# Two-sequence block: Fourier mixing, spatial gating, convolutional gated feed-forward

A Trainium2 kernel in Tile, and a series of changes to it. Each change is traced through the code, then its result is given.

The kernel queues nearly all of its work with `at(slot, order, fn, ...)`, so slots and orders give the sequence in which instructions are written. Large products run as seven-product block schemes (`Step`, with right operands held in a `Stage`); each fp32 operand is split into a float32r high and low part and multiplied in three passes on tensor. Mix stages combine Fourier and gating terms per pair of token tiles, `Up` computes the first feed-forward product with a three-tap convolution and a gate, and `Down` accumulates the second product over three groups of K tiles through `c_d`. Working tiles share tag "u" (43 slots of 1,024 columns), tag "h" (14 slots of 512 columns) and eight PSUM banks. Tile supplies the semaphores and hands out slots at first writes; a tile's slot returns after its last reader.

## The inputs

The reference program's inputs, by name, type and shape:

~~~text
x_prompt: float32 [1, 2048, 1024]
x_sample: float32 [1, 1024, 1024]
pre_mix_norm: float32 [1, 1024]
w_in: float32 [1, 1024, 1536]
sgu_norm: float32 [1, 4, 128]
w_spatial: float32 [1, 4, 128, 128]
b_spatial: float32 [1, 4, 128]
w_out: float32 [1, 1024, 1024]
post_mix_norm: float32 [1, 1024]
pre_ffn_norm: float32 [1, 1024]
w_up: float32 [1, 1024, 5632]
conv_w: float32 [1, 3, 5632]
conv_b: float32 [1, 5632]
w_down: float32 [1, 2816, 1024]
post_ffn_norm: float32 [1, 1024]
~~~

## The kernel

This version passes the check below. Parts that the changes do not touch are left out, as marked.

~~~python
import math
from collections import defaultdict
from contextlib import ExitStack
import numpy as np
import concourse.bass as bass
import concourse.tile as tile
from concourse import mybir
from concourse._compat import with_exitstack
F32 = mybir.dt.float32
F32R = mybir.dt.float32r
I32 = mybir.dt.int32
AF = mybir.ActivationFunctionType
ALU = mybir.AluOpType
D = 1024
FF = 2816
NFT = FF // 128
EPS = 1e-6
NT = 3072
SEQS = (2048, 1024)
TOK0 = (0, 2048)
def _tiles(b, par, kt):
    if b == 0:
        return 4 * par + kt, 8 + 4 * par + kt
    return 16 + 4 * par + kt, 16 + 4 * par + 2 + kt
@with_exitstack
def tile_trunk(
    ctx: ExitStack,
    tc: tile.TileContext,
    xT, xc, x_po, g_pre, wfT, wuv, rdft, g_sgu, wsT, b_sp,
    w1p, w2p, w1q, w2q, wg, g_pm, g_pf, w_up, cw, cb, wd, g_po,
    tab0, tab1, pm, ident, jrev, y,
):
    nc = tc.nc
    U = ctx.enter_context(tc.tile_pool(name="u", bufs=43))
    H = ctx.enter_context(tc.tile_pool(name="h", bufs=14))
    C = ctx.enter_context(tc.tile_pool(name="c", bufs=1))
    S = ctx.enter_context(tc.tile_pool(name="s", bufs=3))
    def unit(name, dt=F32, shape=(128, 1024)):
        return U.tile(list(shape), dt, tag="u", name=name)
    def half(name, dt=F32, shape=(128, 512)):
        return H.tile(list(shape), dt, tag="h", name=name)
    consts = []
    def const(name, src, shape):
        t = C.tile(list(shape), F32, name=name, tag=name)
        consts.append((t, src))
        return t
    def const_load():
        for t, src in consts:
            nc.sync.dma_start(t, src)
        consts.clear()
# ... lines 51 to 53 left out
    xo_d = tc.dram_tile([3, 7, 128, 4, 512], F32, name="xo_d")
    wo_d = tc.dram_tile([4, NFT // 2, 128, 512], F32, name="wo_d")
    g_d = tc.dram_tile([128, NFT, NT], F32, name="g_d")
    c_d = tc.dram_tile([24, 128, 2, 512], F32, name="c_d")
    ws_d = tc.dram_tile([NFT, 4, 128, 512], F32, name="ws_d")
    gpre = const("gpre", g_pre, [128, 8])
    idt = const("idt", ident, [128, 128])
    jt = const("jt", jrev, [128, 128])
    gpf = const("gpf", g_pf, [128, 8])
    bsp = const("bsp", b_sp, [128, 4])
    cwt = const("cwt", cw, [128, 2 * NFT, 3])
    cbt = const("cbt", cb, [128, 2 * NFT])
    vec = nc.vector
    power = C.tile([128, 8], F32, name="power")
    nc.gpsimd.memset(power, -0.5)
    class Rsqrt:
        def __init__(self, ss, k, n, name, out=None):
            v = S.tile([128, k], F32, tag=f"nv{k}", name=f"{name}_v")
            self.y = S.tile([128, k], F32, tag=f"ny{k}", name=f"{name}_y") if out is None else out
            nc.gpsimd.tensor_scalar(v, ss, 1.0 / n, EPS, op0=ALU.mult, op1=ALU.add)
            nc.gpsimd.tensor_tensor(self.y, v, power[:, :k], op=ALU.pow)
        def col(self, i):
            return self.y[:, i : i + 1]
    def split(src, h, l, eng=None):
        nc.scalar.copy(h, src)
        (eng or vec).tensor_tensor(l, src, h.bitcast(F32), op=ALU.subtract)
    def split_scaled(src, col, h, l):
        nc.scalar.mul(h, src, col)
        vec.scalar_tensor_tensor(l, src, col, h.bitcast(F32), op0=ALU.mult, op1=ALU.subtract)
    PS = ctx.enter_context(tc.tile_pool(name="ps", bufs=8, space=bass.MemoryType.PSUM))
    def bank(name):
        return PS.tile([128, 512], F32, tag="b", name=name)
    events = defaultdict(list)
    LOAD, PREP, MM, OUT, STORE = range(5)
    def at(slot, order, fn, *args):
        events[slot].append((order, len(events[slot]), fn, args))
    B11, B21, T4, T2, T3, T1, B22 = range(7)
    def right_sums(t1, b11, b12, b21, b22, last=True):
        nc.gpsimd.tensor_tensor(t1, b12, b11, op=ALU.subtract)
        nc.gpsimd.tensor_tensor(b12, b22, b12, op=ALU.subtract)
        nc.gpsimd.tensor_tensor(b11, b12, b11, op=ALU.add)
        if last:
            nc.gpsimd.tensor_tensor(b21, b11, b21, op=ALU.subtract)
    class Stage:
        def __init__(self, name, n, srcs):
            self.name, self.n, self.srcs = name, n, srcs
            self.raw, self.op = {}, [None] * 7
        def load(self, j, parts=(0, 2)):
            for a in parts:
                m = min(2, self.n - a)
                if m > 0:
                    r = unit(f"sr{self.name}{j}{a}", F32, (128, 2, 512))
                    self.srcs(j, a, m, r)
                    self.raw.setdefault(j, []).extend(r[:, i] for i in range(m))
        def prep(self, j, ks=range(4)):
            for k in ks:
                if k >= self.n:
                    return
                r = self.raw[j][k]
                t = unit(f"so{self.name}{j}{k}", F32R, (128, 2, 512))
                nc.scalar.copy(t[:, 0], r)
                eng = vec if k % 2 == 0 or self.name == 'x0' and j in (B11, T2) else nc.gpsimd
                eng.tensor_tensor(t[:, 1], r, t[:, 0].bitcast(F32), op=ALU.subtract)
                self.raw[j][k] = None
                self.op[j] = (self.op[j] or []) + [t]
    class Step:
        POOL = ()
        ORDER = tuple(range(7))
        LEAD = 2
        CHAIN = ()
        def __init__(self, stage, nm):
            self.stage, self.nm, self.n = stage, nm, stage.n
            self.w, self.p = {}, {}
        def load(self):
            self.raw = [unit(f"ra{i}{self.nm}", F32, (128, 8, 128))[:, : 2 * self.n] for i in range(2)]
            self.fetch()
        def sums(self):
            n = self.n
            a11, a12 = self.raw[0][:, :n], self.raw[0][:, n:]
            a21, a22 = self.raw[1][:, :n], self.raw[1][:, n:]
            s1, s2, s3, s4 = (half(f"s{i}{self.nm}", F32, (128, 4, 128))[:, :n] for i in range(4))
            nc.gpsimd.tensor_tensor(s1, a21, a22, op=ALU.add)
            nc.gpsimd.tensor_tensor(s2, s1, a11, op=ALU.subtract)
            nc.gpsimd.tensor_tensor(s3, a11, a21, op=ALU.subtract)
            nc.gpsimd.tensor_tensor(s4, a12, s2, op=ALU.subtract)
            self.left = [a11, a12, a22, s2, s3, s1, s4]
        def prep(self, j):
# ... lines 141 to 145 left out
            t = unit(f"w{j}{self.nm}", F32R, (128, 2, 4, 128))[:, :, : self.n]
            split(src, t[:, 0], t[:, 1], nc.gpsimd if j in self.POOL else None)
            self.w[j] = t
        def mm(self, j):
# ... lines 150 to 152 left out
            for k in range(n):
                for a, b in ((0, 0), (0, 1), (1, 0)):
# ... lines 155 to 157 left out
                    )
        def post(self, j):
            p, nm = self.p, self.nm
            if j == 0:
                self.u = half(f"u{nm}")
                nc.scalar.copy(self.u, p[0])
            elif j == 1:
                self.c11 = half(f"c11{nm}")
                vec.tensor_add(self.c11, self.u, p[1])
            elif j == 3:
                vec.tensor_add(self.u, self.u, p[3])
            elif j == 4:
                self.c21 = half(f"c21{nm}")
                vec.tensor_add(self.c21, self.u, p[4])
            elif j == 5:
                self.c22 = half(f"c22{nm}")
                vec.tensor_add(self.c22, self.c21, p[5])
                vec.tensor_sub(self.c21, self.c21, p[2])
                vec.tensor_add(self.u, self.u, p[5])
            elif j == 6:
                vec.tensor_add(self.u, self.u, p[6])
                self.c12 = self.u
        def quads(self, i):
            return (self.c21, self.c22) if i else (self.c11, self.c12)
    def place(s, step, which=None):
        step.s0, step.by = (s, 1) if which is None else (s + which, 2)
    def pos(step, k):
        return step.s0 + min(k, 0) + step.by * min(max(k, 0), 6) + max(k - 6, 0)
    def steps(step, ahead=2):
        at(pos(step, -6), LOAD, step.load)
        at(pos(step, -ahead), PREP - 0.2, step.sums)
        products(step)
    def products(step):
        for i, j in enumerate(step.ORDER):
            at(pos(step, i) - step.LEAD, PREP, step.prep, j)
            at(pos(step, i), MM, step.mm, j)
            at(pos(step, i), OUT, step.post, j)
    def turnover(s, stage, order=tuple(range(7)), lead=6, span=10):
        for n in range(28):
            j, k = order[n // 4], n % 4
            d = s - lead + n * span // 28
            if k % 2 == 0:
                at(d - 3, LOAD, stage.load, j, (k,))
            at(d, PREP + 0.1, stage.prep, j, (k,))
# ... lines 202 to 205 left out
    rall = C.tile([128, 24], F32, name="rall")
# ... lines 207 to 209 left out
    def wft_load(q):
        wft.append(unit(f"wft{q}", F32, (128, 4, 256)))
        nc.sync.dma_start(wft[q], wfT[:, :, q * 256 : q * 256 + 256])
    def ws_load():
        raws["ws"] = half("wsr", F32, (128, 4, 128))
        nc.sync.dma_start(raws["ws"], wsT)
        nc.sync.dma_start(gsg, g_sgu)
    def ws_split():
        split(raws.pop("ws"), wsh, wsl)
# ... lines 219 to 234 left out
    def wf_store():
        for e in range(2):
            for i in range(4):
                nc.sync.dma_start(wf_d[e, i], wf[e][i].bitcast(F32).rearrange("p k n -> p (k n)"))
    def wf_reload(i):
        for e in range(2):
            wf[e][i] = unit(f"wg{e}{i}", F32R, (128, 2, 512))
            nc.sync.dma_start(wf[e][i].bitcast(F32).rearrange("p k n -> p (k n)"), wf_d[e, i])
    stats = {}
    class Stat:
        def __init__(self, pr):
            self.pr, self.xc = pr, []
            stats[pr] = self
        def load(self):
            for j in range(2):
                t = unit(f"xc{self.pr}{j}")
                nc.sync.dma_start(t, xc[2 * self.pr + j])
                self.xc.append(t)
        def scale(self):
            pr = self.pr
            ss = S.tile([128, 2], F32, tag="ss1", name=f"ss1_{pr}")
# ... lines 256 to 258 left out
        def root(self):
            pr = self.pr
            self.r = Rsqrt(self.ss, 2, D, f"r1_{pr}", out=rall[:, 2 * pr : 2 * pr + 2])
    class Fourier:
        def __init__(self, n):
            self.n = n
        def load(self):
            self.xr = unit(f"xT{self.n}")
            nc.sync.dma_start(self.xr, xT[self.n])
        def prep(self):
            self.h, self.l = unit(f"xh{self.n}", F32R), unit(f"xl{self.n}", F32R)
            split(self.xr, self.h, self.l)
# ... lines 271 to 280 left out
        def out(self):
            self.zt = half(f"z{self.n}")
            vec.tensor_scalar(self.zt, self.pz, stats[self.n // 2].r.col(self.n % 2), None, op0=ALU.mult)
        def store(self):
            nc.sync.dma_start(z_d[self.n], self.zt)
# ... lines 286 to 293 left out
        def scale(self, q):
            for k in range(4):
                t = raws["uv", q][k // 2][:, k % 2]
                vec.tensor_scalar(t, t, gpre[:, 4 * (q % 2) + k : 4 * (q % 2) + k + 1], None, op0=ALU.mult)
# ... lines 298 to 303 left out
        def prep_first(self, j):
            q = (B11, B21).index(j)
            self.raw[j] = [t[:, e] for t in raws["uv", q] for e in range(2)]
            self.prep(j)
    class Gate(Step):
        def __init__(self, stage, pr):
            super().__init__(stage, f"g{pr}")
            self.pr = pr
        def fetch(self):
            for i in range(2):
                nc.sync.dma_start(self.raw[i].rearrange("p k n -> p (k n)"), xT[2 * self.pr + i])
        def post(self, j):
            p, v = self.p, vec.tensor_tensor
            if j == 0:
                self.u = half(f"u{self.nm}")
                nc.scalar.copy(self.u, p[0])
            elif j == 1:
                self.v2 = unit(f"v2{self.nm}", F32, (128, 2, 512))
                self.u2 = unit(f"u2{self.nm}", F32, (128, 2, 512))
                v(self.v2[:, 0], self.u, p[1], op=ALU.add)
            elif j == 3:
                v(self.u, self.u, p[3], op=ALU.add)
            elif j == 4:
                v(self.v2[:, 1], self.u, p[4], op=ALU.add)
            elif j == 5:
                v(self.u2[:, 1], self.v2[:, 1], p[5], op=ALU.add)
                v(self.v2[:, 1], self.v2[:, 1], p[2], op=ALU.subtract)
                v(self.u, self.u, p[5], op=ALU.add)
            elif j == 6:
                v(self.u2[:, 0], self.u, p[6], op=ALU.add)
        def gelu(self, t, j):
            nc.scalar.activation(t[:, j], t[:, j], AF.Gelu_apprx_tanh, scale=stats[self.pr].r.col(j))
        def vout(self, j):
            if j == 0:
                self.vs = S.tile([128, 8], F32, tag="vs", name=f"vs{self.nm}")
# ... lines 339 to 345 left out
        def uout(self, j):
            self.gelu(self.u2, j)
        def vscale(self):
            self.rv = Rsqrt(self.vs, 8, 128, f"rv{self.nm}")
# ... lines 350 to 356 left out
        def vsplit(self):
            self.vh = unit(f"vh{self.nm}", F32R, (128, 2, 512))
            self.vl = unit(f"vl{self.nm}", F32R, (128, 2, 512))
            split(self.v2, self.vh, self.vl)
# ... lines 361 to 420 left out
    NB = 12
    SB, SA = NB, NB + 7 * 12
# ... lines 423 to 500 left out
    pmt = C.tile([128, 2], F32R, name="pmt")
    WP, WQ, WG, W4 = [], [], [], []
    def pm_load():
# ... lines 504 to 506 left out
        pmr = S.tile([128, 2], F32, tag="pmr", bufs=1, name="pmr")
        nc.sync.dma_start(pmr, pm)
        vec.tensor_copy(pmt, pmr)
    def wg_load(i):
        raws["g", i] = unit(f"wgr{i}")
        nc.sync.dma_start(raws["g", i], wg[i])
    def wg_split(i):
        h, l = unit(f"wgh{i}", F32R), unit(f"wgl{i}", F32R)
        split(raws.pop(("g", i)), h, l)
        WG.append((h, l, 128))
# ... lines 517 to 534 left out
    def w4_split():
        a, b = raws.pop("4")
        nc.gpsimd.tensor_tensor(a[:96], a[:96], b[:96], op=ALU.add)
        h = unit("w4h", F32R)
        nc.scalar.copy(h[:96], a[:96])
        vec.tensor_sub(h[64:96], a[64:96], h[64:96].bitcast(F32))
        W4.append(h)
    def product(o0, o1, aparts, wparts, first=True, last=True, chain=False):
        n_last = len(aparts) - 1
        for i, ((ah, al), (w_h, w_l, n)) in enumerate(zip(aparts, wparts)):
            for a, w, st, sp in (
                (ah, w_h, first and i == 0, False), (ah, w_l, False, False), (al, w_h, False, last and i == n_last)
            ):
                for c, o in ((0, o0), (1, o1)):
                    nc.tensor.matmul(
                        o, lhsT=a, rhs=w[:n, c * 512 : (c + 1) * 512], start=st, stop=sp, skip_group_check=chain
                    )
    OFFS = (0, 128, 260, 384)
    p4z = [C.tile([128, 96], F32, name=f"p4z{i}") for i in range(2)]
    for t in p4z:
        vec.memset(t, 0.0)
    GROUPS = [(0, 3), (6, 4), (14, 4)]
    KPAIRS = [(k0 + i, k0 + n + i) for k0, n in GROUPS for i in range(n)]
    def wd_load(i):
        ka, kb = KPAIRS[i]
        bs = [half(f"wd{i}{q}") for q in range(4)]
        for q in range(4):
            c = (q % 2) * 512
            nc.sync.dma_start(bs[q], wd[(ka, kb)[q // 2], :, c : c + 512])
        raws["wd", i] = bs
    def wd_sums(i):
        t1 = half(f"wt{i}")
        bs = raws["wd", i]
        right_sums(t1, *bs, False)
        nc.gpsimd.tensor_tensor(bs[2], bs[2], bs[0], op=ALU.subtract)
        bs.append(t1)
    def wd_store(i):
        b11, b12, b21, _, t1 = raws.pop(("wd", i))
        for q, t in enumerate((t1, b11, b12, b21)):
            nc.sync.dma_start(wo_d[q, i], t)
    class Side:
        def __init__(self, b, par):
            self.b, self.par, self.n = b, par, SEQS[b] // 256
            self.zz, self.hl = {}, {}
        def load(self, st):
            zz = unit(f"zz{self.b}{self.par}{st}", F32, (128, 2, 512))
            c0 = (0, 16)[self.b] + st
            nc.sync.dma_start(zz[:, 0], z_d[c0])
            nc.sync.dma_start(zz[:, 1], z_d[c0 + self.n])
            self.zz[st] = zz
        def prep(self, sts):
            for st in sts:
                zz = self.zz[st]
                vec.tensor_tensor(zz[:, 0], zz[:, 0], zz[:, 1], op=(ALU.add, ALU.subtract)[self.par])
            for st in sts:
                hl = unit(f"ehl{self.b}{self.par}{st}", F32R, (128, 2, 512))
                split(self.zz.pop(st)[:, 0], hl[:, 0], hl[:, 1])
                self.hl[st] = (hl[:, 0], hl[:, 1])
    class Mix:
        def __init__(self, i, side, kt):
            self.i, self.side, self.kt = i, side, kt
            self.b, self.par, self.n = side.b, side.par, side.n
            self.nm = f"{self.b}{self.par}{kt}"
            self.tiles = _tiles(self.b, self.par, kt)
            self.special = self.par == 0 and kt == 0
            self.raw, self.th, self.tl = {}, {}, {}
            self.g, self.xr, self.e, self.t1 = {}, {}, {}, {}
        def tload(self, cs):
            t = unit(f"tr{self.nm}{cs}", F32, (128, 8, 128))[:, : self.n]
            nc.sync.dma_start(t, (tab0, tab1)[self.b][cs, self.par, self.kt])
            self.raw[cs] = t
        def tprep(self, cs):
            self.th[cs] = unit(f"th{self.nm}{cs}", F32R, (128, 8, 128))[:, : self.n]
            self.tl[cs] = unit(f"tl{self.nm}{cs}", F32R, (128, 8, 128))[:, : self.n]
            split(self.raw.pop(cs), self.th[cs], self.tl[cs])
# ... lines 610 to 629 left out
        def turn(self):
            self.pT, self.pT4 = bank(f"pT{self.nm}"), bank(f"pT4{self.nm}")
            for q, o in enumerate(OFFS):
                nc.tensor.transpose(self.pT[:, q * 128 : (q + 1) * 128], self.pqs[:, o : o + 128], idt)
            nc.tensor.transpose(self.pT4[:96, 0:128], self.p4, idt)
        def turned(self):
# ... lines 636 to 638 left out
            q4 = S.tile([96, 128], F32R, tag="q4", bufs=2, name=f"q4{self.nm}")
# ... lines 640 to 651 left out
        def even_out(self):
            self.es = unit(f"es{self.nm}", F32, (128, 2, 512))
            for c in range(2):
                nc.scalar.copy(self.es[:, c], self.x[c])
        def odd(self):
            self.o = [bank(f"o{c}{self.nm}") for c in range(2)]
            product(*self.o, self.Q, WQ, chain=True)
# ... lines 659 to 674 left out
        def centre_out(self):
            sc = 1.0 / math.sqrt(SEQS[self.b])
            row = self.row = S.tile([2, 352], F32, tag="row", bufs=1, name=f"row{self.nm}")
# ... lines 678 to 681 left out
        def centre_turn(self):
            pst = self.pst = bank(f"pst{self.nm}")
            for q, (o, w) in enumerate(((0, 128), (128, 128), (256, 96))):
                nc.tensor.transpose(pst[:w, 2 * q : 2 * q + 2], self.row[:, o : o + w], idt[:2, :2])
        def centre_turned(self):
            nm, pst = self.nm, self.pst
            h = S.tile([128, 4], F32R, tag="sph", bufs=1, name=f"sph{nm}")
            l = S.tile([128, 4], F32R, tag="spl", bufs=1, name=f"spl{nm}")
            q4 = S.tile([96, 2], F32R, tag="sq4", bufs=1, name=f"sq4{nm}")
            split(pst[:, 0:4], h, l)
            nc.scalar.copy(q4, pst[:96, 4:6])
            vec.tensor_sub(q4[32:64], pst[32:64, 4:6], q4[32:64].bitcast(F32))
            self.sp = (h, l, q4)
        def centre_mm(self):
            h, l, q4 = self.sp
            self.mid = [bank(f"mid{c}{self.nm}") for c in range(2)]
            mid = [m[:2] for m in self.mid]
            product(*mid, [(h[:, 2 * q : 2 * q + 2], l[:, 2 * q : 2 * q + 2]) for q in range(2)], WP, last=False)
            for c in range(2):
                nc.tensor.matmul(mid[c], lhsT=q4, rhs=W4[0][:96, c * 512 : (c + 1) * 512], start=False, stop=True)
        def load(self):
            for i in range(2):
                t = self.tiles[i]
                gr = half(f"gr{self.nm}{i}", F32, (128, 4, 128))
                nc.sync.dma_start(gr, gT_d[:, :, t * 128 : (t + 1) * 128])
                self.g[i] = gr
        def xload(self):
            for i in range(2):
                xr = unit(f"xr{self.nm}{i}")
                nc.sync.dma_start(xr, x_po[self.tiles[i]])
                self.xr[i] = xr
        def gprep(self, i):
            gh = half(f"gh{self.nm}{i}", F32R, (128, 4, 128))
            gl = half(f"gl{self.nm}{i}", F32R, (128, 4, 128))
            split(self.g[i], gh, gl)
            self.g[i] = [(gh[:, h], gl[:, h]) for h in range(4)]
        def direct(self):
            product(*self.o, self.g[0], WG, first=False, chain=True)
        def direct_out(self):
            for c in range(2):
                vec.tensor_add(self.ds[:, c], self.ds[:, c], self.o[c])
        def mirrored(self):
            self.m = [bank(f"m{c}{self.nm}") for c in range(2)]
            product(*self.m, self.g[1], WG)
        def mirrored_out(self):
            for c in range(2):
                vec.tensor_add(self.es[:, c], self.es[:, c], self.m[c])
        def norm(self):
            nm = self.nm
            ss = S.tile([128, 2], F32, tag="ss2", name=f"ss2{nm}")
            scr = unit(f"scr{nm}", F32, (128, 2, 512))
            self.x1 = [self.ds.rearrange("p c n -> p (c n)"), self.es.rearrange("p c n -> p (c n)")]
            scr = scr.rearrange("p c n -> p (c n)")
            for i in (1, 0):
                nc.scalar.activation(scr, self.x1[i], AF.Square, accum_out=ss[:, i : i + 1])
            self.ss2 = ss
        def rs2(self):
            self.r2 = Rsqrt(self.ss2, 2, D, f"r2{self.nm}")
        def residual(self):
            for i in (1, 0):
                m = self.x1[i]
                vec.scalar_tensor_tensor(m, m, self.r2.col(i), gpm, op0=ALU.mult, op1=ALU.mult)
                nc.gpsimd.tensor_tensor(m, m, self.xr[i], op=ALU.add)
        def squares(self):
            ss3 = self.ss3 = S.tile([128, 2], F32, tag="ss3", name=f"ss3{self.nm}")
            for i in (1, 0):
                nc.scalar.activation(self.xr[i], self.x1[i], AF.Square, accum_out=ss3[:, i : i + 1])
        def rs3(self):
            self.r3 = Rsqrt(self.ss3, 2, D, f"r3{self.nm}")
        def norm2(self):
            for i in (1, 0):
                nc.scalar.mul(self.xr[i], self.x1[i], self.r3.col(i))
        def xagain(self, i):
            self.xr[i] = unit(f"xa{self.nm}{i}")
            nc.sync.dma_start(self.xr[i], x1_d[self.tiles[i]])
        def squares_again(self, i):
            ss3 = self.ss3 = S.tile([128, 2], F32, tag="ss3", name=f"ss3{self.nm}{i}")
# ... lines 759 to 763 left out
        def rs_again(self, i):
            vec.tensor_add(self.ss3[:, 0:1], self.ss3[:, 0:1], self.ss3[:, 1:2])
            self.r3 = Rsqrt(self.ss3[:, 0:1], 1, D, f"r3{self.nm}{i}")
        def norm_again(self, i):
            nc.scalar.mul(self.xr[i], self.xr[i], self.r3.col(0))
        def x1store(self):
            for j in range(2):
                nc.sync.dma_start(x1_d[self.tiles[j]], self.x1[j])
# ... lines 772 to 786 left out
        def place(self, j, op):
            t = self.tiles[j]
            return xo_d[t // 8, op, :, :, (t % 4) * 128 : (t % 4) * 128 + 128]
# ... lines 790 to 795 left out
        def eload(self, j):
            e = unit(f"he{self.nm}{j}", F32, (128, 8, 128))
            nc.sync.dma_start(e[:, 0:4], self.place(j, B11))
            nc.sync.dma_start(e[:, 4:8], self.place(j, B21))
            self.e[j] = e
        def sums(self, j):
            t1 = half(f"t1{self.nm}{j}", F32, (128, 4, 128))
            e, o = self.e[j], self.xr[j]
            right_sums(t1, e[:, 0:4], o[:, 0:4], e[:, 4:8], o[:, 4:8], False)
            self.t1[j] = t1
        def sums_last(self, j):
            e = self.e[j]
            vec.tensor_sub(e[:, 4:8], e[:, 0:4], e[:, 4:8])
        def tstore(self, j):
            e, o = self.e[j], self.xr[j]
            for op, src in ((T1, self.t1[j]), (T3, o[:, 0:4]), (T2, e[:, 0:4]), (T4, e[:, 4:8])):
                nc.sync.dma_start(self.place(j, op), src)
# ... lines 813 to 827 left out
    for i in range(2):
        at(B1 - 8 + i, LOAD, wf_load, "p", i, w1p[i * 128 : i * 128 + 128], w2p[i * 128 : i * 128 + 128])
        at(B1 - 8 + i, PREP, wf_split, "p", i, ALU.add, WP)
        at(B1 - 8 + i, LOAD, wf_load, "q", i, w2q[i * 128 : i * 128 + 128], w1q[i * 128 : i * 128 + 128])
        at(B1 - 8 + i, PREP, wf_split, "q", i, ALU.subtract, WQ)
    at(B1 - 8, LOAD, w4_load)
    at(B1 - 4, PREP, w4_split)
    for i in range(4):
        at(B1 - 3 + i // 2, LOAD, wg_load, i)
        at(B1, PREP, wg_split, i)
    def together(*fns):
        for f in fns:
            f()
    LATE = B1 + 83
    for i, m in enumerate(mixes):
        s = B1 + 4 * i
        for cs in range(2):
            at(s - 6 + cs, LOAD, m.tload, cs)
            at(s - 4 + cs, PREP, m.tprep, cs)
        at(s - 2, MM, m.dft)
        at(s - 2, OUT, m.dft_out)
        at(s - 1, MM, m.turn)
        at(s - 1, OUT, m.turned)
        at(s - 3, LOAD, m.load)
        at(s - 1, OUT - 0.5, m.gprep, 1)
        at(s, MM, m.even)
        at(s, OUT, m.even_out)
        if m.special:
            at(s - 2, MM, m.centre)
            at(s - 2, OUT, m.centre_out)
            at(s - 1, MM, m.centre_turn)
            at(s - 1, OUT, m.centre_turned)
            at(s, MM, m.centre_mm)
        at(s + 1, LOAD, m.xload)
        at(s + 1, PREP, m.mirrored)
        at(s + 1, PREP - 0.5, m.odd)
        at(s + 1, OUT, m.odd_out)
        at(s + 1, PREP, m.gprep, 0)
        at(s + 2, OUT + 0.5, m.mirrored_out)
        at(s + 3, MM - 0.5, m.direct)
        at(s + 3, MM, m.direct_out)
        at(s + 3 + 4 * (i == 11), OUT + 0.7, m.norm)
        at(s + 4 + 6 * (i == 11), PREP - 0.1, m.rs2)
        at(s + 4 + 6 * (i == 11), OUT + 0.5, m.residual)
        at(s + 7 + 6 * (i == 11), STORE, m.x1store)
        if i < 10:
            at(s + 5, OUT + 0.5, m.squares)
            at(s + 6, PREP - 0.1, m.rs3)
            at(s + 6, OUT + 0.6, m.norm2)
            t = (s + 7, s + 7)
        else:
            t = (LATE + 56 * (i - 10), LATE + 28 + 56 * (i - 10))
            for j in range(2):
                at(t[j] - 9, LOAD, m.xagain, j)
                at(t[j] - 6, OUT + 0.5, m.squares_again, j)
                at(t[j] - 5, OUT + 0.5, m.rs_again, j)
                at(t[j] - 2, PREP, m.norm_again, j)
        for j in range(2):
            at(t[j], OUT + 0.5, m.hturn, j)
            at(t[j] + 2, STORE, m.hstore, j)
            if m.par == 1:
                at(t[j] + (2 if i < 10 else 7), LOAD, m.eload, j)
                at(t[j] + (3 + j if i < 10 else 8), OUT + 0.8, m.sums, j)
                at(t[j] + (5 + j if i < 10 else 10), PREP + 0.8, m.sums_last, j)
                at(t[j] + (6 + j if i < 10 else 11), STORE, m.tstore, j)
    halo = C.tile([128, 2 * NFT], F32, name="halo")
    part = C.tile([128, 2 * NFT], F32, name="part")
    fix = C.tile([128, 2 * NFT], F32, name="fix")
    class Up(Step):
        POOL = (4,)
        ORDER = (B11, T2, T3, T1, T4, B22, B21)
        def __init__(self, stage, blk, ft):
            super().__init__(stage, f"u{blk}_{ft}")
            self.blk, self.ft, self.t, self.src = blk, ft, {}, {}
            self.LEAD = 3 if blk else 2
        def fetch(self):
            for i in range(2):
                nc.sync.dma_start(self.raw[i].rearrange("p k n -> p (k n)"), w_up[i * NFT + self.ft])
        def sstore(self):
            for j in range(3, 7):
                nc.sync.dma_start(ws_d[self.ft, j - 3], self.left[j].rearrange("p k n -> p (k n)"))
        def load_left(self, j):
            t = self.src[j] = half(f"a{j}{self.nm}", F32, (128, 4, 128))
            c = 512 * (j > 0)
            src = w_up[(j == 2) * NFT + self.ft, :, c : c + 512] if j < 3 else ws_d[self.ft, j - 3]
            nc.sync.dma_start(t.rearrange("p k n -> p (k n)"), src)
        def prep(self, j):
            if self.blk == 0:
                return super().prep(j)
            t = unit(f"w{j}{self.nm}", F32R, (128, 2, 4, 128))
            split(self.src.pop(j), t[:, 0], t[:, 1], nc.gpsimd if j in self.POOL else None)
            self.w[j] = t
        def post(self, j):
            p = self.p
            if j == B11:
                self.u = half(f"u{self.nm}")
                nc.scalar.copy(self.u, p[j])
            elif j == T2:
                self.v = half(f"v{self.nm}")
                vec.tensor_add(self.v, self.u, p[j])
            elif j == T3:
                self.r = half(f"r{self.nm}")
                vec.tensor_add(self.r, self.v, p[j])
            elif j == T1:
                self.c22 = p[j]
                vec.tensor_add(self.v, self.v, p[j])
                vec.tensor_add(p[j], self.r, p[j])
            elif j == T4:
                self.c21 = p[j]
                vec.tensor_sub(p[j], self.r, p[j])
            elif j == B22:
                self.c12 = p[j]
                vec.tensor_add(p[j], self.v, p[j])
            else:
                self.c11 = p[j]
                vec.tensor_add(p[j], self.u, p[j])
# ... lines 944 to 950 left out
        def taps(self, gu, which):
# ... lines 952 to 956 left out
            def add(d, a, w):
                vec.scalar_tensor_tensor(d, a, w, d, op0=ALU.mult, op1=ALU.add)
# ... lines 959 to 970 left out
            elif blk == 1:
# ... lines 972 to 976 left out
                )
            elif which == 0:
                add(te[:, 0:256], o[:, 0:256], w2)
                add(te[:, 1:257], o[:, 0:256], w0)
                add(te[:, 257:512], o[:, 257:512], w0)
                add(te[:, 257:512], o[:, 256:511], w2)
                add(te[:, 256:257], o[:, 511:512], w2)
            else:
                add(to[:, 0:256], e[:, 0:256], w0)
                add(to[:, 0:256], e[:, 1:257], w2)
                add(to[:, 257:512], e[:, 257:512], w2)
                add(to[:, 256:511], e[:, 257:512], w0)
                add(to[:, 511:512], e[:, 256:257], w0)
        def gate(self):
            ga = self.t[0]
            nc.scalar.activation(ga, ga, AF.Gelu_apprx_tanh)
            nc.gpsimd.tensor_tensor(ga, ga, self.t[1], op=ALU.mult)
        def store(self):
            c0 = self.blk * 1024
            nc.sync.dma_start(g_d[:, self.ft, c0 : c0 + 1024], self.t[0].rearrange("p c n -> p (c n)"))
    def last_token():
        nc.scalar.activation(fix[:, 0:NFT], fix[:, 0:NFT], AF.Gelu_apprx_tanh)
        vec.tensor_mul(fix[:, 0:NFT], fix[:, 0:NFT], fix[:, NFT : 2 * NFT])
    def last_token_store():
        nc.sync.dma_start(g_d[:, :, 1023], fix[:, 0:NFT])
    s = B1 + 4 * len(mixes)
    for blk in range(3):
        def x_src(j, a, m, dst, blk=blk):
            nc.sync.dma_start(dst[:, :m], xo_d[blk, j, :, a : a + m])
        stage = Stage(f"x{blk}", 4, x_src)
        if blk == 1:
            for i in range(NFT // 2):
                at(s + 7 * i + 22, LOAD, wd_load, i)
                at(s + 7 * i + 25, PREP, wd_sums, i)
                at(s + 7 * i + 29, STORE, wd_store, i)
        if blk:
            turnover(s, stage, Up.ORDER, 12, 22)
        else:
            for i, j in enumerate(Up.ORDER):
                d = s + max(2 * i - 3, -2)
                at(d - 1 - (i > 0), LOAD, stage.load, j)
                at(d, PREP - 0.3, stage.prep, j)
        for ft in range(NFT):
            u = Up(stage, blk, ft)
            pair = ft < 2 or ft > NFT - 3
            place(s - 7 * (ft % 2) if pair else s, u, ft % 2 if pair else None)
            first = blk == 0 and ft < 2
            if first:
                u.POOL = ()
                at(u.s0 - 2, LOAD, u.load)
                at(u.s0 - 2, PREP - 0.2, u.sums)
                products(u)
            elif blk == 0:
                steps(u, 3)
            else:
                for i, j in enumerate(u.ORDER):
                    at(pos(u, i) - 6, LOAD, u.load_left, j)
                products(u)
            if blk == 0:
                at(u.s0 + (4 if pair else 2), STORE, u.sstore)
            at(pos(u, 4), OUT + 0.1, u.centre, 1)
            at(pos(u, 4) + 1, OUT + 0.2, u.taps, 1, 0)
# ... lines 1039 to 1042 left out
            at(pos(u, 10), OUT + 0.3, u.gate)
            at(pos(u, 12), STORE, u.store)
            s += 7
        if blk == 1:
            at(s + 5, OUT + 0.5, last_token)
            at(s + 6, STORE, last_token_store)
    gpo = None
    def po_load():
        nonlocal gpo
        gpo = unit("gpo")
        nc.sync.dma_start(gpo, g_po)
    class Down(Step):
        ORDER = (B11, B21, T2, T1, T3, B22, T4)
        CHAIN = (B11, T2, T3, T4)
        def __init__(self, stage, q, tp):
            super().__init__(stage, f"d{q}_{tp}")
            self.q, self.tp = q, tp
            self.k0 = GROUPS[q][0]
            self.closing = q == 2 and tp > 9
        def fetch(self):
            for i in range(2):
                t = 2 * self.tp + i
                nc.sync.dma_start(
                    self.raw[i], g_d[:, self.k0 : self.k0 + 2 * self.n, t * 128 : (t + 1) * 128]
                )
        def cstore(self):
            for i in range(2):
                for h in range(2):
                    nc.sync.dma_start(c_d[2 * self.tp + i, :, h], self.c[i][h])
        def cload(self):
            self.c = []
            for i in range(2):
                c = unit(f"c{i}{self.nm}", F32, (128, 2, 512))
                nc.sync.dma_start(c, c_d[2 * self.tp + i])
                self.c.append(c)
        def post(self, j):
            p, add = self.p, vec.tensor_add
            new = {B11: 0, T2: 1, T3: 3, T4: 2}.get(j)
            if j == B11 and self.q == 0:
                self.c = [[None, None], [None, None]]
            if self.q == 0 and new is not None:
                self.c[new // 2][new % 2] = half(f"c{new}{self.nm}")
                nc.scalar.copy(self.c[new // 2][new % 2], p[j])
            (c11, c12), (c21, c22) = self.c if self.q == 0 else ((c[:, 0], c[:, 1]) for c in self.c)
            if self.q or new is None:
                c = {B11: c11, B21: c11, T2: c12, T1: c12, B22: c12, T3: c22, T4: c21}[j]
                add(c, c, p[j])
            if j == T3:
                add(c22, c22, p[T1])
        def cstore2(self, i):
            nc.sync.dma_start(c_d[2 * self.tp + i], self.c[i])
        def squares(self):
            ss = self.ss = S.tile([128, 2], F32, tag="ss4", name=f"ss4{self.nm}")
            self.x1 = [unit(f"x1{i}{self.nm}", F32, (128, 2, 512)) for i in range(2)]
            for i in (1, 0):
                nc.scalar.activation(self.x1[i], self.c[i], AF.Square, accum_out=ss[:, i : i + 1])
        def xload(self):
            for i in (1, 0):
                nc.sync.dma_start(self.x1[i].rearrange("p c n -> p (c n)"), x1_d[2 * self.tp + i])
        def scale(self):
            self.r = Rsqrt(self.ss, 2, D, f"r4{self.nm}")
        def closing_load(self):
            self.sq = [half(f"sq{i}{self.nm}") for i in range(2)]
            self.x1 = [unit(f"x1{i}{self.nm}", F32, (128, 2, 512)) for i in range(2)]
            self.ss = S.tile([128, 4], F32, tag="ssl", bufs=1, name="ssl")
            self.xload()
        def square(self, i, h):
            c, one = self.c[i][:, h], slice(2 * h + i, 2 * h + i + 1)
            nc.scalar.activation(self.sq[h], c, AF.Square, accum_out=self.ss[:, one])
            nc.gpsimd.tensor_tensor(c, c, gpo[:, h * 512 : h * 512 + 512], op=ALU.mult)
        def closing_out(self):
            ss = self.ss[:, 0:2]
# ... lines 1115 to 1117 left out
            nc.scalar.mul(c, c, r.col(1))
            nc.gpsimd.tensor_tensor(c, c, self.x1[1][:, 0], op=ALU.add)
            for i, h in ((0, 0), (1, 1), (0, 1)):
                c = self.c[i][:, h]
                vec.scalar_tensor_tensor(c, c, r.col(i), self.x1[i][:, h], op0=ALU.mult, op1=ALU.add)
            for i, h in ((0, 0), (1, 1), (1, 0), (0, 1)):
                nc.sync.dma_start(y[2 * self.tp + i, :, h * 512 : h * 512 + 512], self.c[i][:, h])
        def yout(self, i):
            cf = self.c[i].rearrange("p c n -> p (c n)")
            vec.scalar_tensor_tensor(cf, cf, self.r.col(i), gpo, op0=ALU.mult, op1=ALU.mult)
            nc.gpsimd.tensor_tensor(self.c[i], self.c[i], self.x1[i], op=ALU.add)
        def ystore(self, i):
            nc.sync.dma_start(y[2 * self.tp + i], self.c[i].rearrange("p c n -> p (c n)"))
    for q in range(3):
        def w_src(j, a, m, dst, q=q):
            k0, n = GROUPS[q]
            kk = KPAIRS.index((k0, k0 + n)) + a
            if j in (B11, B21, B22):
                k = k0 + a + (0 if j == B11 else n)
                c = 512 if j == B22 else 0
                src = wd[k : k + m, :, c : c + 512]
            else:
                src = wo_d[(T1, T2, T3, T4).index(j), kk : kk + m]
            nc.sync.dma_start(dst[:, :m], src.rearrange("k p n -> p k n"))
        stage = Stage(f"w{q}", GROUPS[q][1], w_src)
        turnover(s, stage, Down.ORDER, *(() if q else (10, 14)))
        if q == 2:
            at(s - 2, LOAD, po_load)
        for tp in range(12):
            d = Down(stage, q, tp)
            place(s, d)
            steps(d, 3)
            if q == 0:
                at(s + 8, STORE, d.cstore)
                s += 7
                continue
            at(s - 2, LOAD, d.cload)
            if q == 1:
                at(s + 8, STORE, d.cstore2, 0)
                at(s + 8, STORE, d.cstore2, 1)
            elif tp == 11:
                at(s + 1, LOAD, d.closing_load)
                at(s + 2, OUT + 0.1, d.square, 0, 0)
                at(s + 4, OUT + 0.1, d.square, 1, 1)
# ... lines 1162 to 1164 left out
            else:
                e = 3 if d.closing else 0
                at(s + 10 - e, MM, d.squares)
                at(s + 11 - e, LOAD, d.xload)
                at(s + 11 - e, PREP + 0.5, d.scale)
                at(s + 12 - e, PREP + 0.5, d.yout, 1)
                at(s + 14 - e, OUT + 0.3, d.yout, 0)
                at(s + 14 - e, STORE, d.ystore, 1)
                at(s + 15 - e, STORE, d.ystore, 0)
            s += 7
    with tc.manual_schedule():
# ... lines 1176 to 1185 left out
_PO = np.concatenate([np.concatenate(_po(2048)), 2048 + np.concatenate(_po(1024))])
_SLOT = np.concatenate([np.arange(0, 128, 2), np.arange(1, 128, 2)])
# ... lines 1188 to 1227 left out
    def qrows(w):
        w = w.reshape(252, D)
        return np.concatenate([w[:128], pad(4), w[128:]])
# ... lines 1231 to 1254 left out
_NAMES = [
# ... lines 1256 to 1259 left out
def kernel(**inputs):
# ... lines 1261 to 1265 left out
    args = [
        nc.dram_tensor(n, arrays[n].shape, mybir.dt.from_np(arrays[n].dtype), kind="ExternalInput").ap()
        for n in _NAMES
    ]
    y = nc.dram_tensor("y", (24, 128, D), F32, kind="ExternalOutput").ap()
# ... lines 1271 to 1278 left out
~~~

## The check

Each version is built for the chip and then run in the instruction-level simulator with its race detector on. The run must end, and the outputs must be finite and agree with the reference within bounds. A version can fail by a data race (a PSUM bank conflict among them), a semaphore race, a deadlock, NaN or inf, wrong values, a read of memory that it has not written, or a refusal by the build. The simulator fills memory that was never written with NaN and refuses most reads of bytes that still belong to an earlier tile. Tile gives a tile its slot at its first write; tiles of one tag take their slots in the order in which the code first writes them, while other ready work may be reordered; a deadlock over slots is found when the kernel is built.

## Change 1, to the kernel above

~~~diff
--- before.py
+++ after.py
@@ -112,7 +112,7 @@
                 r = self.raw[j][k]
                 t = unit(f"so{self.name}{j}{k}", F32R, (128, 2, 512))
                 nc.scalar.copy(t[:, 0], r)
-                eng = vec if k % 2 == 0 or self.name == 'x0' and j in (B11, T2) else nc.gpsimd
+                eng = vec if k % 2 == 0 or self.name in ('w1', 'w2') or self.name == 'x0' and j in (B11, T2) else nc.gpsimd
                 eng.tensor_tensor(t[:, 1], r, t[:, 0].bitcast(F32), op=ALU.subtract)
                 self.raw[j][k] = None
                 self.op[j] = (self.op[j] or []) + [t]
@@ -562,12 +562,16 @@
             c = (q % 2) * 512
             nc.sync.dma_start(bs[q], wd[(ka, kb)[q // 2], :, c : c + 512])
         raws["wd", i] = bs
-    def wd_sums(i):
-        t1 = half(f"wt{i}")
+    def wd_sums(i, n):
         bs = raws["wd", i]
-        right_sums(t1, *bs, False)
-        nc.gpsimd.tensor_tensor(bs[2], bs[2], bs[0], op=ALU.subtract)
-        bs.append(t1)
+        if n == 0:
+            bs.append(half(f"wt{i}"))
+        b11, b12, b21, b22, t1 = bs
+        out, x, y, op = (
+            (t1, b12, b11, ALU.subtract), (b12, b22, b12, ALU.subtract),
+            (b11, b12, b11, ALU.add), (b21, b21, b11, ALU.subtract),
+        )[n]
+        nc.gpsimd.tensor_tensor(out, x, y, op=op)
     def wd_store(i):
         b11, b12, b21, _, t1 = raws.pop(("wd", i))
         for q, t in enumerate((t1, b11, b12, b21)):
@@ -858,7 +862,8 @@
             at(s - 1, MM, m.centre_turn)
             at(s - 1, OUT, m.centre_turned)
             at(s, MM, m.centre_mm)
-        at(s + 1, LOAD, m.xload)
+        n = s + 3 if i < 11 else B1 + 64
+        at(s + 1 if i < 11 else n - 1, LOAD, m.xload)
         at(s + 1, PREP, m.mirrored)
         at(s + 1, PREP - 0.5, m.odd)
         at(s + 1, OUT, m.odd_out)
@@ -866,10 +871,10 @@
         at(s + 2, OUT + 0.5, m.mirrored_out)
         at(s + 3, MM - 0.5, m.direct)
         at(s + 3, MM, m.direct_out)
-        at(s + 3 + 4 * (i == 11), OUT + 0.7, m.norm)
-        at(s + 4 + 6 * (i == 11), PREP - 0.1, m.rs2)
-        at(s + 4 + 6 * (i == 11), OUT + 0.5, m.residual)
-        at(s + 7 + 6 * (i == 11), STORE, m.x1store)
+        at(n, OUT + 0.7, m.norm)
+        at(n + 1, PREP - 0.1, m.rs2)
+        at(n + 1, OUT + 0.5, m.residual)
+        at(n + 4, STORE, m.x1store)
         if i < 10:
             at(s + 5, OUT + 0.5, m.squares)
             at(s + 6, PREP - 0.1, m.rs3)
@@ -900,6 +905,8 @@
             super().__init__(stage, f"u{blk}_{ft}")
             self.blk, self.ft, self.t, self.src = blk, ft, {}, {}
             self.LEAD = 3 if blk else 2
+            if blk:
+                self.POOL = (T3, T4, B21)
         def fetch(self):
             for i in range(2):
                 nc.sync.dma_start(self.raw[i].rearrange("p k n -> p (k n)"), w_up[i * NFT + self.ft])
@@ -1006,9 +1013,11 @@
         stage = Stage(f"x{blk}", 4, x_src)
         if blk == 1:
             for i in range(NFT // 2):
-                at(s + 7 * i + 22, LOAD, wd_load, i)
-                at(s + 7 * i + 25, PREP, wd_sums, i)
-                at(s + 7 * i + 29, STORE, wd_store, i)
+                d = s + 10 + 12 * i
+                at(d, LOAD, wd_load, i)
+                for n in range(4):
+                    at(d + 3 + 2 * n, PREP, wd_sums, i, n)
+                at(d + 11, STORE, wd_store, i)
         if blk:
             turnover(s, stage, Up.ORDER, 12, 22)
         else:
@@ -1018,7 +1027,7 @@
                 at(d, PREP - 0.3, stage.prep, j)
         for ft in range(NFT):
             u = Up(stage, blk, ft)
-            pair = ft < 2 or ft > NFT - 3
+            pair = ft < 2 or ft > NFT - 3 and blk < 2
             place(s - 7 * (ft % 2) if pair else s, u, ft % 2 if pair else None)
             first = blk == 0 and ft < 2
             if first:
@@ -1140,7 +1149,7 @@
                 src = wo_d[(T1, T2, T3, T4).index(j), kk : kk + m]
             nc.sync.dma_start(dst[:, :m], src.rearrange("k p n -> p k n"))
         stage = Stage(f"w{q}", GROUPS[q][1], w_src)
-        turnover(s, stage, Down.ORDER, *(() if q else (10, 14)))
+        turnover(s, stage, Down.ORDER, *((7, 12), (16, 20), (7, 11))[q])
         if q == 2:
             at(s - 2, LOAD, po_load)
         for tp in range(12):
~~~

The change moves some subtractions between vector and gpsimd, splits `wd_sums` into four timed steps, delays the last mix's tail, unpairs the last two `Up` tiles of block 2 and retimes the `Down` turnovers. Two things are to be checked: whether first writes of tag "u" can always find one of 43 slots, and whether each `wd_sums` step reads operands that `wd_store` later finds complete.

`n` becomes `B1 + 64` for the last mix, so its `ds` and `es` live until `x1store` at `B1 + 68`. Block 0 starts at `B1 + 48`. At `B1 + 63` the lasting holders are 28 `x0` tiles, `ds`, `es`, `gpm`, two `xr`, four raw tiles of the third and fourth `Up` and four gate tiles of the first two: 41. Two slots remain for `w` tiles; a third `w` waits only for a tensor product whose operands are already written. At `s - 7` the unpaired end of block 2 holds 28 `x2`, four `w`, two gate, five raw and three prepared `w0` tiles, 42. The `w1` turnover peaks at 21 `w0`, 14 `w1`, four raw, three `w` and one `ra`, 43. When the `w2` preparations begin, a first write may ask for a 44th slot, but it likewise waits only for a product whose operands are written. Slots suffice.

`wd_sums` runs at d+3, d+5, d+7 and d+9, and `wd_store` at d+11. Step 0 appends `t1` from the loaded `b12` and `b11`; step 1 overwrites `b12`, step 2 `b11` from the new `b12`, step 3 `b21` from the new `b11`. Each operand precedes its reader, and all five list entries are final when popped.

Verdict: it passes the check.

Result: the version passed the check.

## Change 2, on top of change 1

~~~diff
--- before.py
+++ after.py
@@ -112,7 +112,7 @@
                 r = self.raw[j][k]
                 t = unit(f"so{self.name}{j}{k}", F32R, (128, 2, 512))
                 nc.scalar.copy(t[:, 0], r)
-                eng = vec if k % 2 == 0 or self.name in ('w1', 'w2') or self.name == 'x0' and j in (B11, T2) else nc.gpsimd
+                eng = vec if k % 2 == 0 or self.name[0] == 'w' or self.name == 'x0' and j in (B11, T2) else nc.gpsimd
                 eng.tensor_tensor(t[:, 1], r, t[:, 0].bitcast(F32), op=ALU.subtract)
                 self.raw[j][k] = None
                 self.op[j] = (self.op[j] or []) + [t]
@@ -720,10 +720,11 @@
             split(self.g[i], gh, gl)
             self.g[i] = [(gh[:, h], gl[:, h]) for h in range(4)]
         def direct(self):
-            product(*self.o, self.g[0], WG, first=False, chain=True)
+            self.m = [bank(f"d{c}{self.nm}") for c in range(2)]
+            product(*self.m, self.g[0], WG)
         def direct_out(self):
             for c in range(2):
-                vec.tensor_add(self.ds[:, c], self.ds[:, c], self.o[c])
+                vec.tensor_add(self.ds[:, c], self.ds[:, c], self.m[c])
         def mirrored(self):
             self.m = [bank(f"m{c}{self.nm}") for c in range(2)]
             product(*self.m, self.g[1], WG)
@@ -862,8 +863,7 @@
             at(s - 1, MM, m.centre_turn)
             at(s - 1, OUT, m.centre_turned)
             at(s, MM, m.centre_mm)
-        n = s + 3 if i < 11 else B1 + 64
-        at(s + 1 if i < 11 else n - 1, LOAD, m.xload)
+        at(s + 1, LOAD, m.xload)
         at(s + 1, PREP, m.mirrored)
         at(s + 1, PREP - 0.5, m.odd)
         at(s + 1, OUT, m.odd_out)
@@ -871,10 +871,10 @@
         at(s + 2, OUT + 0.5, m.mirrored_out)
         at(s + 3, MM - 0.5, m.direct)
         at(s + 3, MM, m.direct_out)
-        at(n, OUT + 0.7, m.norm)
-        at(n + 1, PREP - 0.1, m.rs2)
-        at(n + 1, OUT + 0.5, m.residual)
-        at(n + 4, STORE, m.x1store)
+        at(s + 3 + 4 * (i == 11), OUT + 0.7, m.norm)
+        at(s + 4 + 6 * (i == 11), PREP - 0.1, m.rs2)
+        at(s + 4 + 6 * (i == 11), OUT + 0.5, m.residual)
+        at(s + 7 + 6 * (i == 11), STORE, m.x1store)
         if i < 10:
             at(s + 5, OUT + 0.5, m.squares)
             at(s + 6, PREP - 0.1, m.rs3)
@@ -904,9 +904,6 @@
         def __init__(self, stage, blk, ft):
             super().__init__(stage, f"u{blk}_{ft}")
             self.blk, self.ft, self.t, self.src = blk, ft, {}, {}
-            self.LEAD = 3 if blk else 2
-            if blk:
-                self.POOL = (T3, T4, B21)
         def fetch(self):
             for i in range(2):
                 nc.sync.dma_start(self.raw[i].rearrange("p k n -> p (k n)"), w_up[i * NFT + self.ft])
@@ -1027,7 +1024,7 @@
                 at(d, PREP - 0.3, stage.prep, j)
         for ft in range(NFT):
             u = Up(stage, blk, ft)
-            pair = ft < 2 or ft > NFT - 3 and blk < 2
+            pair = ft < 2 or ft > NFT - 3
             place(s - 7 * (ft % 2) if pair else s, u, ft % 2 if pair else None)
             first = blk == 0 and ft < 2
             if first:
@@ -1149,7 +1146,7 @@
                 src = wo_d[(T1, T2, T3, T4).index(j), kk : kk + m]
             nc.sync.dma_start(dst[:, :m], src.rearrange("k p n -> p k n"))
         stage = Stage(f"w{q}", GROUPS[q][1], w_src)
-        turnover(s, stage, Down.ORDER, *((7, 12), (16, 20), (7, 11))[q])
+        turnover(s, stage, Down.ORDER, *((14, 18), (16, 20), (7, 11))[q])
         if q == 2:
             at(s - 2, LOAD, po_load)
         for tp in range(12):
~~~

The change gives `direct` its own banks through `self.m`, restores the last mix's timing, the default `LEAD` and `POOL` and the pairing in `Up`, and starts the `w0` turnover earlier. Two things are to be checked: whether `ds` receives both the `odd` product in `self.o` and the `direct` product, and whether the 43 "u" slots can serve the `w0` tiles while block 2 finishes.

`odd` opens `self.o` with `product(*self.o, self.Q, WQ, chain=True)`, whose first matmul per bank carries `start=True`. In the version it starts from, `direct` went into those banks with `first=False`; its matmuls met written elements and added, as the Trainium skill's PSUM page states. One add in `direct_out` therefore carried odd plus direct into `ds`. Now `direct` fills two fresh banks and `direct_out` adds `self.m` alone. The diff leaves `odd_out` unchanged, so nothing takes over the odd sum: `ds` is short by exactly the `WQ` product in all 12 mixes. Rebinding `self.m` is harmless, since `mirrored_out` at s+2 precedes `direct` at s+3.

Block 2 again ends in a pair, from `s - 14`. There 28 `x2` tiles, three `w` tiles at `LEAD` 2, two gate tiles, four raw and two prepared `w0` tiles make 39 of 43, and every two slots free four more. The slots hold.

The missing term passes through `self.x1[0]`, `norm` and `residual` into the tiles of both sequences, so both outputs are wrong.

Verdict: it gives wrong values.

Result: the version gave wrong values.

~~~text
output 0 (1, 2048, 1024): relative error 3.100e-01 (under 2e-2 is asked for); farthest at (0, 463, 299): -0.26314449310302734 for 3.5038318634033203
output 1 (1, 1024, 1024): relative error 3.118e-01 (under 2e-2 is asked for); farthest at (0, 352, 884): 1.6810381412506104 for -2.3857638835906982
~~~

## Change 3, to the kernel above

~~~diff
--- before.py
+++ after.py
@@ -1052,8 +1052,6 @@
         gpo = unit("gpo")
         nc.sync.dma_start(gpo, g_po)
     class Down(Step):
-        ORDER = (B11, B21, T2, T1, T3, B22, T4)
-        CHAIN = (B11, T2, T3, T4)
         def __init__(self, stage, q, tp):
             super().__init__(stage, f"d{q}_{tp}")
             self.q, self.tp = q, tp
@@ -1068,27 +1066,42 @@
         def cstore(self):
             for i in range(2):
                 for h in range(2):
-                    nc.sync.dma_start(c_d[2 * self.tp + i, :, h], self.c[i][h])
+                    nc.sync.dma_start(c_d[2 * self.tp + i, :, h], self.quads(i)[h])
         def cload(self):
             self.c = []
             for i in range(2):
                 c = unit(f"c{i}{self.nm}", F32, (128, 2, 512))
                 nc.sync.dma_start(c, c_d[2 * self.tp + i])
                 self.c.append(c)
+        def cadd(self, i):
+            for h in range(2):
+                eng = vec if i == 0 and self.q == 2 else nc.gpsimd
+                eng.tensor_tensor(self.c[i][:, h], self.c[i][:, h], self.quads(i)[h], op=ALU.add)
         def post(self, j):
+            if not self.closing:
+                return super().post(j)
             p, add = self.p, vec.tensor_add
-            new = {B11: 0, T2: 1, T3: 3, T4: 2}.get(j)
-            if j == B11 and self.q == 0:
-                self.c = [[None, None], [None, None]]
-            if self.q == 0 and new is not None:
-                self.c[new // 2][new % 2] = half(f"c{new}{self.nm}")
-                nc.scalar.copy(self.c[new // 2][new % 2], p[j])
-            (c11, c12), (c21, c22) = self.c if self.q == 0 else ((c[:, 0], c[:, 1]) for c in self.c)
-            if self.q or new is None:
-                c = {B11: c11, B21: c11, T2: c12, T1: c12, B22: c12, T3: c22, T4: c21}[j]
-                add(c, c, p[j])
-            if j == T3:
-                add(c22, c22, p[T1])
+            (c11, c12), (c21, c22) = ((c[:, 0], c[:, 1]) for c in self.c)
+            if j == 0:
+                self.u = half(f"u{self.nm}")
+                nc.scalar.copy(self.u, p[0])
+            elif j == 1:
+                add(c11, c11, p[1])
+                nc.gpsimd.tensor_tensor(c11, c11, self.u, op=ALU.add)
+            elif j == 2:
+                vec.tensor_sub(c21, c21, p[2])
+            elif j == 3:
+                add(self.u, self.u, p[3])
+                add(c12, c12, self.u)
+            elif j == 4:
+                add(self.u, self.u, p[4])
+                add(c21, c21, self.u)
+                add(c22, c22, self.u)
+            elif j == 5:
+                add(c22, c22, p[5])
+                add(c12, c12, p[5])
+            elif j == 6:
+                add(c12, c12, p[6])
         def cstore2(self, i):
             nc.sync.dma_start(c_d[2 * self.tp + i], self.c[i])
         def squares(self):
~~~

The change gives `Down` the default `ORDER` and no `CHAIN`, uses `Step.post` for tiles that are not closing, adds `cadd`, and rewrites the closing `post`. Two things are to be checked: whether `self.c` receives the sums in `quads` before `cstore2` and `squares` use it, and whether `c22` is complete when `square(1, 1)` reads and scales it.

For q 1 and 2, `cload` fills `self.c` from `c_d`. Tiles that are not closing now run `Step.post`, which writes `self.c11`, `self.c21`, `self.c22` and `self.c12`, never `self.c`. Only `cadd` joins the two, and the diff adds no `at(...)` for it; the scheduling lines are untouched and were written before the method existed. At q 1 `cstore2` therefore writes back what `cload` read, and at q 2 `squares` and `yout` use the same sums. `GROUPS` gives 6, 8 and 8 of the 22 K tiles: tiles with `tp` up to 9 keep 6 of them, the two closing ones lose the 8 of q 1. This spoils every row of both sequences.

For `tp == 11`, `square(1, 1)` stands at s+4, order `OUT + 0.1`. With the default `ORDER`, `add(c22, c22, p[5])` runs at s+5. The square sum misses that product, and `c22` is multiplied by `gpo` before the unscaled `p[5]` is added. This second fault spoils the last closing tile as well. A third lies in `c21`: `wd_sums` still stores `T4` negated, as `b21` minus the new `b11`, while both forms of `post` subtract `p[2]`.

Verdict: it gives wrong values.

Result: the version gave wrong values.

~~~text
output 0 (1, 2048, 1024): relative error 6.671e-01 (under 2e-2 is asked for); farthest at (0, 970, 282): -3.350877046585083 for 4.683043956756592
output 1 (1, 1024, 1024): relative error 6.220e-01 (under 2e-2 is asked for); farthest at (0, 717, 74): 3.0343282222747803 for -5.688337326049805
~~~

## Change 4, on top of change 1

~~~diff
--- before.py
+++ after.py
@@ -1149,7 +1149,7 @@
                 src = wo_d[(T1, T2, T3, T4).index(j), kk : kk + m]
             nc.sync.dma_start(dst[:, :m], src.rearrange("k p n -> p k n"))
         stage = Stage(f"w{q}", GROUPS[q][1], w_src)
-        turnover(s, stage, Down.ORDER, *((7, 12), (16, 20), (7, 11))[q])
+        turnover(s, stage, Down.ORDER, *((7, 13), (16, 20), (7, 11))[q])
         if q == 2:
             at(s - 2, LOAD, po_load)
         for tp in range(12):
~~~

The change lengthens the span of the `w0` turnover from 12 to 13 slots, with its lead kept at 7. Two things are to be checked: whether every operand tile in `stage.op` is prepared before the first `Down` step's `mm` reads it, and whether the resulting order of first writes to tag "u" lets each tile get one of the 43 slots.

Stage `w0` has three tiles per operand, prepared at `s - 7 + n * 13 // 28`. The third tile of the seven operands, n = 2, 6, 10, 14, 18, 22 and 26, falls at s-7, s-5, s-3, s-1, s+1, s+3 and s+5. The first `Down` step multiplies them at s to s+6. The closest pair is the last, s+5 against s+6, so every list in `stage.op` is full before `mm` reads it.

Call s-7 P, the start of block 2's last `Up`. At P the "u" tag holds 28 `x2` tiles, four `w` tiles (`LEAD` 3), two gate tiles of the preceding `Up`, five raw `w0` tiles and three prepared ones: 42. From P on, each product of that `Up` is the last reader of four `x2` tiles. At P+1 the sum is 24 + 4 + 2 + 4 + 4 plus two raw tiles of `Down`, 40; at P+2 it is 39, at P+4 at most 34. The 21 `w0` tiles arrive at fewer than two a slot on average. Each first write thus finds a slot that earlier code frees.

Verdict: it passes the check.

Result: the version passed the check.

## Change 5, on top of change 1

~~~diff
--- before.py
+++ after.py
@@ -112,7 +112,7 @@
                 r = self.raw[j][k]
                 t = unit(f"so{self.name}{j}{k}", F32R, (128, 2, 512))
                 nc.scalar.copy(t[:, 0], r)
-                eng = vec if k % 2 == 0 or self.name in ('w1', 'w2') or self.name == 'x0' and j in (B11, T2) else nc.gpsimd
+                eng = vec if k % 2 == 0 or self.name[0] == 'w' or self.name == 'x0' and j in (B11, T2) else nc.gpsimd
                 eng.tensor_tensor(t[:, 1], r, t[:, 0].bitcast(F32), op=ALU.subtract)
                 self.raw[j][k] = None
                 self.op[j] = (self.op[j] or []) + [t]
@@ -862,7 +862,7 @@
             at(s - 1, MM, m.centre_turn)
             at(s - 1, OUT, m.centre_turned)
             at(s, MM, m.centre_mm)
-        n = s + 3 if i < 11 else B1 + 64
+        n = s + 3 if i < 11 else B1 + 65
         at(s + 1 if i < 11 else n - 1, LOAD, m.xload)
         at(s + 1, PREP, m.mirrored)
         at(s + 1, PREP - 0.5, m.odd)
@@ -1027,7 +1027,7 @@
                 at(d, PREP - 0.3, stage.prep, j)
         for ft in range(NFT):
             u = Up(stage, blk, ft)
-            pair = ft < 2 or ft > NFT - 3 and blk < 2
+            pair = ft < 2 or ft > NFT - 3
             place(s - 7 * (ft % 2) if pair else s, u, ft % 2 if pair else None)
             first = blk == 0 and ft < 2
             if first:
@@ -1149,7 +1149,7 @@
                 src = wo_d[(T1, T2, T3, T4).index(j), kk : kk + m]
             nc.sync.dma_start(dst[:, :m], src.rearrange("k p n -> p k n"))
         stage = Stage(f"w{q}", GROUPS[q][1], w_src)
-        turnover(s, stage, Down.ORDER, *((7, 12), (16, 20), (7, 11))[q])
+        turnover(s, stage, Down.ORDER, *((14, 18), (16, 20), (7, 11))[q])
         if q == 2:
             at(s - 2, LOAD, po_load)
         for tp in range(12):
~~~

The change puts all `w0` subtractions on vector, delays the last mix's tail by one slot, pairs the last two `Up` tiles of block 2 again, and starts the `w0` turnover at lead 14 over span 18. Two things are to be checked: whether the 43 "u" slots can hold `w0` tiles beside the paired `Up` tiles, and whether `ds` and `es` of the last mix release without blocking `x0` tiles.

The pair at the end of block 2 starts at P = s-14 and reads `x2` operand i at P+2i and P+2i+1. `w0` tiles are prepared at `s - 14 + n * 18 // 28`. At P the tag holds 28 `x2`, four `w`, two gate tiles, four raw and two prepared `w0` tiles, 40; at P+1 it is 28 + 4 + 2 + 3 + 3, again 40; at P+2 the first operand's four tiles are gone and 37 remain. Supply stays ahead, since two slots free four tiles and ask for about two or three. The last `w0` tile comes at s+2, before its product at s+6.

The last mix's `ds` and `es` live until `x1store` at `B1 + 69`. The last `x0` tiles are prepared at `B1 + 57`, and that slot ends at 40 or fewer. At `B1 + 64` lasting holders are 28 `x0`, `ds`, `es`, `gpm`, two `xr`, four raw and four gate tiles, 41. Two `w` tiles fit; the next, for `T4`, needs the `T3` product, whose operands are written and which does not wait for the mix. `residual` then frees `xr` and `gpm`.

Verdict: it passes the check.

Result: the version passed the check.

## Change 6, on top of change 1

~~~diff
--- before.py
+++ after.py
@@ -862,8 +862,8 @@
             at(s - 1, MM, m.centre_turn)
             at(s - 1, OUT, m.centre_turned)
             at(s, MM, m.centre_mm)
-        n = s + 3 if i < 11 else B1 + 64
-        at(s + 1 if i < 11 else n - 1, LOAD, m.xload)
+        n = s + 3 if i < 10 else B1 + 62 + 6 * (i - 10)
+        at(s + 1 if i < 10 else n - 1, LOAD, m.xload)
         at(s + 1, PREP, m.mirrored)
         at(s + 1, PREP - 0.5, m.odd)
         at(s + 1, OUT, m.odd_out)
~~~

The change delays `xload`, `norm`, `rs2`, `residual` and `x1store` of the last two mixes, to begin around `B1 + 62` and `B1 + 68`. Two things are to be checked: whether the 43 "u" slots suffice while `ds` and `es` of both mixes stay live among the `x0` and `Up` tiles, and whether `x1store` writes `x1_d` before `xagain` and `hturn` need those rows.

Mixes 10 and 11 get `n` of `B1 + 62` and `B1 + 68`; block 0 starts at `B1 + 48`. By `B1 + 62` these "u" tiles have readers still to come: 28 `x0`, `ds` and `es` of both mixes, `gpm`, two `xr` of mix 10, four gate tiles of the first two `Up` tiles and two raw tiles of the third: 41. Two slots pass `w` tiles and `scr`. At `B1 + 63` the fourth `Up` loads two raw tiles: 43.

The next first write is the third `Up`'s `T1` tile, by `split` on scalar, and the vector subtraction in that `split` reads it. `residual`, written later on vector, must precede mix 10's `x1store`; `gate` is written later on scalar. The kernel writes its events inside `tc.manual_schedule()`, which makes both engines issue their instructions in the order written. The raw tiles wait for later `prep` and `sums`, the `x0` tiles for later products, mix 11 for `B1 + 68`. Every holder stands behind `T1`, and `T1` waits for a slot.

The `x1_d` order is correct: stores at `B1 + 66` and `B1 + 72`, `xagain` from `B1 + 74` and `B1 + 130`. The build never gets there.

Verdict: it deadlocks.

Result: the version deadlocked.

~~~text
DeadlockException: Deadlock detected!
Tile w5u0_2_7339 (needed by I-7340, InstTensorCopy from kernel.py::78) is waiting for a slot of tag 'u' of pool 'u' (bufs=43); all of that tag's slots are held by em110_6628, em111_6837, es110_6568, es111_6782, gpm_3383, ra0u0_2_7146, ra0u0_3_7331, ra1u0_2_7147, ra1u0_3_7332, sox000_6848, sox001_6851, sox002_6854, sox003_6857, sox010_7171, sox011_7174, sox012_7177, sox013_7180, sox020_7060, sox021_7063, sox022_7066, sox023_7069, sox030_6881, sox031_6884, sox032_6887, sox033_6890, sox040_6952, sox041_6955, sox042_6958, sox043_6961, sox050_7004, sox051_7007, sox052_7010, sox053_7013, sox060_7116 [cut]
If the tiles on a line above must be live at the same time, raise bufs= for their tag or give some of them another tag.
  line 1280, in kernel: with tile.TileContext(nc) as tc:
~~~
